# A change to a kernel

A Trainium2 kernel in Tile. Each change is traced through the code before it is run; then its result is given, and at the end why.

## The inputs

From the reference program:

~~~python
D_MODEL = 1024
BATCH = 1
SEQ = 128
DEPTH = 2
DEC_BATCH = 1
DEC_SEQ = 256
PAST_LEN = 128
GRID_W = 64
HEAD_DIM = 64
BRANCH_W = D_MODEL // 2
GLA_HEADS = 4
GLA_DV = BRANCH_W // GLA_HEADS
GLA_DK = GLA_DV // 2
GLA_LOWRANK = 16
GLA_TAU = 16.0
GLA_CHUNK = 32
SWA_Q_HEADS = BRANCH_W // HEAD_DIM
SWA_KV_HEADS = 2
SWA_GROUP = SWA_Q_HEADS // SWA_KV_HEADS
SWA_WINDOW = 128
SWA_BLOCK = 128
NA_HEADS = BRANCH_W // HEAD_DIM
NA_ROWS = 8
NA_COLS = 16
MLP_HIDDEN = 4 * D_MODEL
ROPE_BASE = 10000.0
EPS = 1e-6
Q_BLOCK = 128
SPLIT_SIZES = (
    GLA_HEADS * GLA_DK, GLA_HEADS * GLA_DK, GLA_HEADS * GLA_DV, GLA_HEADS * GLA_DV,
    GLA_LOWRANK, GLA_LOWRANK,
    SWA_Q_HEADS * HEAD_DIM, SWA_KV_HEADS * HEAD_DIM, SWA_KV_HEADS * HEAD_DIM,
    NA_HEADS * HEAD_DIM, NA_HEADS * HEAD_DIM, NA_HEADS * HEAD_DIM,
    D_MODEL, D_MODEL, D_MODEL,
)
IN_W = sum(SPLIT_SIZES)
kernel_name = "hybrid_prefix_diffusion_trunk_step"
~~~

The reference program's inputs, by name, type and shape:

~~~text
x_prompt: float32 [1, 128, 1024]
x_sample: float32 [1, 256, 1024]
state_gla: float32 [1, 2, 2, 4, 64, 128]
cache_swa_k: float32 [1, 2, 128, 2, 64]
cache_swa_v: float32 [1, 2, 128, 2, 64]
cache_na_k: float32 [1, 2, 128, 8, 64]
cache_na_v: float32 [1, 2, 128, 8, 64]
c: float32 [1, 1024]
c_ctx: float32 [1024]
w_mod: float32 [2, 1024, 6144]
b_mod: float32 [2, 6144]
norm1: float32 [2, 1024]
norm2: float32 [2, 1024]
w_in: float32 [2, 1024, 6944]
w_a2_f: float32 [2, 16, 256]
b_a_f: float32 [2, 256]
w_a2_b: float32 [2, 16, 256]
b_a_b: float32 [2, 256]
gla_onorm: float32 [2, 128]
qn_swa: float32 [2, 64]
kn_swa: float32 [2, 64]
sink_swa: float32 [2, 8]
qn_na: float32 [2, 64]
kn_na: float32 [2, 64]
rpb_na: float32 [2, 8, 15, 31]
w_pa: float32 [2, 512, 1024]
w_pb: float32 [2, 512, 1024]
w_pc: float32 [2, 512, 1024]
w_o: float32 [2, 1024, 1024]
w_fc1: float32 [2, 1024, 4096]
w_fc2: float32 [2, 4096, 1024]
~~~

## The kernel

This version passes the check below. Parts that the changes do not touch are left out, as marked.

~~~python
from contextlib import ExitStack
import numpy as np
import concourse.bass as bass
import concourse.tile as tile
from concourse import mybir
from concourse._compat import with_exitstack
F32 = mybir.dt.float32
F32R = mybir.dt.float32r
U8 = mybir.dt.uint8
I32 = mybir.dt.int32
AF = mybir.ActivationFunctionType
ALU = mybir.AluOpType
AX = mybir.AxisListType
D = 1024
KT = 8
T = 384
DEPTH = 2
HID = 4096
EPS = 1e-6
BIG = 1.0e30
LEVELS = (64, 32, 16, 8, 4, 2, 1)
OFF = dict(aq=0, ak=256, av=512, ar=1024, al=1536, bq=1568, bk=2080, bv=2208, cq=2336, ck=2848, cv=3360)
GOFF = dict(a=3872, b=4896, c=5920)
CONDS = ((0, slice(0, 128)), (1, slice(128, 384)))
_PAR = [("c", 16)]
# ... lines 26 to 28 left out
PAR = {}
# ... lines 30 to 33 left out
NPAR = _o
@with_exitstack
def trunk_kernel(ctx: ExitStack, tc: tile.TileContext, A: dict):
    nc = tc.nc
    PSUM = bass.MemoryType.PSUM
    pers = ctx.enter_context(tc.tile_pool(name="pers", bufs=1))
    wpool = ctx.enter_context(tc.tile_pool(name="wpool", bufs=3))
    small = ctx.enter_context(tc.tile_pool(name="small", bufs=4))
    npool = ctx.enter_context(tc.tile_pool(name="npool", bufs=1))
    pmm = ctx.enter_context(tc.tile_pool(name="pmm", bufs=4, space=PSUM))
    pbx = ctx.enter_context(tc.tile_pool(name="pbx", bufs=3, space=PSUM))
    pmd = ctx.enter_context(tc.tile_pool(name="pmd", bufs=1, space=PSUM))
    dram = ctx.enter_context(tc.tile_pool(name="dram", bufs=1, space=bass.MemoryType.DRAM))
    def act(out, in_, func=AF.Copy, **kw):
        nc.scalar.activation(out=out, in_=in_, func=func, **kw)
    def tt(out, a, b, op):
        nc.vector.tensor_tensor(out=out, in0=a, in1=b, op=op)
    def stt(out, a, s, b, op0, op1):
        nc.vector.scalar_tensor_tensor(out=out, in0=a, scalar=s, in1=b, op0=op0, op1=op1)
    def ts(out, a, s1, op0, s2=None, op1=None):
        if op1 is None:
            nc.vector.tensor_scalar(out, a, s1, None, op0=op0)
        else:
            nc.vector.tensor_scalar(out, a, s1, s2, op0=op0, op1=op1)
    def mm(out, lhsT, rhs, start=True, stop=True):
        nc.tensor.matmul(out, lhsT, rhs, start=start, stop=stop)
    def mid(ap, n):
        p, m = ap.shape
        return ap.rearrange("p (o m) -> p o m", o=1).to_broadcast([p, n, m])
    def last(ap, n):
        p, m = ap.shape
        return ap.rearrange("p (m o) -> p m o", o=1).to_broadcast([p, m, n])
    def load(name, shape, dt=F32):
        t = pers.tile(shape, dt, name=name)
        nc.sync.dma_start(out=t, in_=A[name])
        return t
    par = load("par", [128, NPAR])
    ident = load("ident", [128, 128])
    def P(n):
        return par[:, PAR[n]]
    xt = {}
    def alloc_x(ct):
        return pers.tile([128, T], F32, tag=f"x{ct}", name=f"x{ct}")
    xdram = dram.tile([D, T], F32, name="xdram")
    def load_x(ct, src):
        xt[ct] = alloc_x(ct)
        nc.sync.dma_start(out=xt[ct], in_=src[ct * 128:(ct + 1) * 128, :])
    for ct in range(KT):
        load_x(ct, A["x"])
    ones = pers.tile([128, 256], F32, name="ones")
    nc.vector.memset(ones, 1.0)
    sT = pers.tile([128, KT, 32], F32, name="sT")
    nc.gpsimd.memset(sT, 0.0)
    th = small.tile([128, 16], F32, tag="s16", name="th")
# ... lines 88 to 90 left out
    consts = {}
    def late_consts():
        consts["swam"] = load("swam", [128, 2, T])
        for name, shape in (("lvl", [128, len(LEVELS) * 128]), ("colok", [128, 64])):
            r = wpool.tile([128, 1024], F32, tag="raw", name="mraw", bufs=NRAW)[:, :shape[1]]
            nc.sync.dma_start(out=r, in_=A[name])
            consts[name] = pers.tile(shape, U8, name=name)
# ... lines 98 to 101 left out
        for i in range(2):
            t_ = pers.tile([128, 640], F32, name=f"tb{i}")
# ... lines 104 to 106 left out
    def rstd(ss, n, inv):
        xe = small.tile([128, 16], F32, tag="rx", name="rx")[:, :n]
        y = small.tile([128, 16], F32, tag="ry", name="ry")[:, :n]
        t = small.tile([128, 16], F32, tag="rt", name="rt")[:, :n]
        ts(xe, ss, inv, ALU.mult, EPS, ALU.add)
        ts(y.bitcast(I32), xe.bitcast(I32), -0.5, ALU.mult, 1597463007.0, ALU.add)
        ts(xe, xe, -0.5, ALU.mult)
        for _ in range(3):
            tt(t, y, y, ALU.mult)
            tt(t, t, xe, ALU.mult)
            stt(y, t, 1.5, y, ALU.add, ALU.mult)
        return y
    class Unit:
        alloc = None
        pre = None
        def __init__(self, srcs, comp, split=True, needs=()):
            self.srcs, self.comp, self.split, self.needs = srcs, comp, split, needs
        def load(self):
            if self.alloc:
                self.raw = self.alloc()
            else:
                self.raw = wpool.tile([128, 1024], F32, tag="raw", name="raw", bufs=NRAW)
            for dst, src in self.srcs:
                nc.sync.dma_start(out=dst(self.raw), in_=src)
        def cut(self):
            if not self.split:
                return
            self.hi = wpool.tile([128, 1024], F32R, tag="whi", name="whi", bufs=NHI)
            self.lo = wpool.tile([128, 1024], F32R, tag="wlo", name="wlo", bufs=NHI)
            n = self.n
            act(self.hi[:, :n], self.raw[:, :n])
            tt(self.lo[:, :n], self.raw[:, :n], self.hi[:, :n], ALU.subtract)
    units = []
    def add_unit(srcs, comp, n=1024, split=True, needs=()):
        u = Unit(srcs, comp, split, needs)
        u.n = n
        units.append(u)
    modcol = [pers.tile([128, 48, 2], F32, name=f"modcol{l}") for l in range(DEPTH)]
    a1 = [pers.tile([128, KT, 2], F32, name=f"a1_{l}") for l in range(DEPTH)]
    a2 = [pers.tile([128, KT, 2], F32, name=f"a2_{l}") for l in range(DEPTH)]
    g1 = [pers.tile([128, KT, 2], F32, name=f"g1_{l}") for l in range(DEPTH)]
    mdst = {}
    def mod_cols(l, acc, n, pt, dst, bias):
        for i in range(n):
            nc.tensor.transpose(pt[:, i, :], acc[:, i * 128:(i + 1) * 128], ident)
        v = pt.rearrange("p n (j r) -> p n r j", j=4)[:, :, 0:2, :]
        nc.vector.tensor_reduce(out=dst, in_=v, axis=AX.X, op=ALU.add)
        tt(dst, dst, last(bias, 2), ALU.add)
    def mod_units(l, cc, acc_alloc, raw_alloc=None):
        w = A["w_mod"][l].rearrange("(k p) n -> p k n", p=128)
        out = []
        for u in range(4):
            def comp(un, u=u):
                if u == 0:
                    mdst["ps"] = pmd.tile([128, 512], F32, tag="md", name="md")
# ... lines 162 to 166 left out
                if u == 3:
                    acc = acc_alloc()
                    act(acc, ps)
                    pc = pbx.tile([128, 4, 128], F32, tag="bx", name="pc")
# ... lines 171 to 183 left out
    def mod_first(kt, raws, acc_alloc):
        w = A["w_mod"][0].rearrange("(k p) n -> p k n", p=128)
        class U:
            needs, n, pre = (), 0, None
            def load(self):
                self.raw = []
                for s_ in range(2):
                    r = raws(s_)
                    nc.sync.dma_start(out=r, in_=w[:, :, s_ * D + kt * 128:s_ * D + kt * 128 + 128])
                    self.raw.append(r)
            def cut(self):
                pass
            def comp(self, _):
                ps = pmd.tile([128, 4, 128], F32, tag="md", name="md")
                for s_ in range(2):
                    for k in range(KT):
                        j = k % 4
                        mm(ps[32 * j:32 * j + 32, s_, :], sT[:, k, :], self.raw[s_][:, k, :], k < 4, k >= 4)
                acc = acc_alloc()[:, 0:256]
                act(acc, ps[:, 0:2, :].rearrange("p s n -> p (s n)"))
                m = modcol[0][:, 0:16, :].rearrange("p (s k) c -> p k s c", s=2)[:, kt]
                mod_cols(0, acc, 2, ps[:, 2:4, :], m, P("bm0")[:, 0:16].rearrange("p (s k) -> p k s", s=2)[:, kt])
                stt(a1[0][:, kt, :], m[:, 1, :], 1.0, P("n10")[:, kt:kt + 1].to_broadcast([128, 2]), ALU.add, ALU.mult)
        return U()
    nst = {}
    def norm_acc(ct):
        sq = npool.tile([128, T], F32, tag="nsq", name="nsq", bufs=2)
        act(sq, xt[ct], AF.Square)
        if ct == 0:
            nst["acc"] = npool.tile([128, T], F32, tag="nacc", name="nacc", bufs=1)
# ... lines 214 to 216 left out
        if ct < KT - 2:
            return
        src = nst["acc"] if ct == KT - 2 else sq
        ps = pbx.tile([128, 4], F32, tag="bx", name="nss")
        for t in range(3):
            mm(ps[:, t:t + 1], src[:, t * 128:(t + 1) * 128], ones[:, 0:1])
        if ct == KT - 2:
            nst["ss"] = small.tile([128, 4], F32, tag="nss", name="nsum", bufs=1)
            ts(nst["ss"][:, 0:3], ps[:, 0:3], 1.0 / D, ALU.mult, EPS, ALU.add)
        else:
            nst["ps"] = ps
    hs = {}
    def norm_head():
        n = small.tile([128, 16], F32, tag="nch", name="nch", bufs=1)
# ... lines 231 to 234 left out
        for _ in range(3):
            for c in range(3):
                c1 = slice(c, c + 1)
                stt(t[:, c1], y[:, c1], xh[:, c1], y[:, c1], ALU.mult, ALU.mult)
            stt(y, t, 1.5, y, ALU.add, ALU.mult)
        pr = pbx.tile([128, T], F32, tag="bx", name="nrs")
        for c in range(3):
            mm(pr[:, c * 128:(c + 1) * 128], y[:, c:c + 1].to_broadcast([128, 128]), ident)
        rs = npool.tile([128, T], F32, tag="nacc", name="nrb", bufs=1)
        act(rs, pr)
        nst["pr"], nst["rs"] = pr, rs
        hs["hh"] = pers.tile([128, KT, T], F32R, tag="hh", name="hh")
        hs["hl"] = pers.tile([128, KT, T], F32R, tag="hl", name="hl")
    def norm_kt(kt, sc, sh, halloc):
        hh, hl = hs["hh"][:, kt, :], hs["hl"][:, kt, :]
        u = npool.tile([128, T], F32, tag="nsq", name="nu", bufs=2)
        tt(u, xt[kt], nst["pr"] if kt == 0 else nst["rs"], ALU.mult)
        h = halloc()
        for c, s_ in CONDS:
            act(hh[:, s_], u[:, s_], AF.Identity, scale=sc[:, kt, c:c + 1], bias=sh[:, kt, c:c + 1])
            ts(h[:, s_], u[:, s_], sc[:, kt, c:c + 1], ALU.mult, sh[:, kt, c:c + 1], ALU.add)
        tt(hl, h, hh, ALU.subtract)
    tasks = []
    done = set()
    def spawn(name, gen):
        tasks.append((name, gen))
    def step(width=2):
        for name, gen in tasks[:width]:
            try:
                with tc.high_priority(offset=HP):
                    next(gen)
            except StopIteration:
                tasks.remove((name, gen))
                done.add(name)
    def drain(names):
        n = 0
        while not all(x in done for x in names):
            step()
            n += 1
            assert n < 100000
    def run(us, rate, la_load=4, la_cut=2):
        n = len(us)
        for i in range(-la_load, n):
            if i + la_load < n:
                us[i + la_load].load()
            if 0 <= i + la_cut < n and i + la_cut >= 0:
                us[i + la_cut].cut()
            if i >= 0:
                u = us[i]
                if u.needs:
                    drain(u.needs)
                if u.pre:
                    u.pre()
                u.comp(u)
                for _ in range(rate(i) if callable(rate) else rate):
                    step()
    def feat_units(w, c0, nk, xin, evac, first_needs=(), nc_=2):
        out = []
        stt_ = {}
        kk = 8 // nc_
        nu = nk // kk
        wid = 128 * nc_
        for u in range(nu):
            def comp(un, u=u):
                hh, hl = xin()
                for c in range(nc_):
                    if u == 0:
                        stt_[c] = pmm.tile([128, T], F32, tag="mm", name="mmf")
                    ps = stt_[c]
                    for i in range(kk):
                        kt = kk * u + i
                        a = i * wid + c * 128
                        wh, wl = un.hi[:, a:a + 128], un.lo[:, a:a + 128]
                        mm(ps, wh, hh(kt), kt == 0, False)
                        mm(ps, wh, hl(kt), False, False)
                        mm(ps, wl, hh(kt), False, kt == nk - 1)
                    if u == nu - 1:
                        evac(c, ps)
            src = w[u * kk * 128:(u + 1) * kk * 128, c0:c0 + wid].rearrange("(k p) n -> p k n", p=128)
            un = Unit([(lambda r: r.rearrange("p (k n) -> p k n", k=kk), src)], comp,
                      needs=first_needs if u == 0 else ())
            un.n = 1024
            out.append(un)
        return out
    def tok_units(l, pieces, evac):
# ... lines 320 to 323 left out
        for u in range(4):
            def comp(un, u=u):
                for t in range(3):
                    if u == 0:
                        stt_[t] = pmm.tile([128, 512], F32, tag="mm", name="mmt")
# ... lines 329 to 349 left out
    def h_in():
        hh, hl = hs["hh"], hs["hl"]
        return (lambda k: hh[:, k, :]), (lambda k: hl[:, k, :])
    def x_update(l, ct, ps, gate):
        for c, s in CONDS:
            stt(xt[ct][:, s], ps[:, s], gate[:, ct, c:c + 1], xt[ct][:, s], ALU.mult, ALU.add)
    def mixer(l, mp):
        M = {}
        us = []
        def mt(shape, tag, bufs, name, dt=F32):
            return mp.tile(shape, dt, tag=tag, name=name, bufs=bufs)
        def t2(name, n=512):
            return mt([128, 512], "t2", 4, name)[:, :n]
        def t3(name):
            return mt([128, 770], "t3", 6, name)
        def w25(name):
            return mt([128, 640], "w25", 4, name)
        def bx(shape, name):
            return pbx.tile(shape, F32, tag="bx", name=name)
# ... lines 369 to 382 left out
        def new_oT(m):
            M["oTh" + m] = mt([128, 4, T], "oTh", 2, "oTh", F32R)
            M["oTl" + m] = mt([128, 4, T], "oTl", 2, "oTl", F32R)
        def prep():
            kctx = t2("kctx", 128)
            nc.sync.dma_start(out=kctx, in_=A["cache_swa_k"][0, l].rearrange("t h d -> t (h d)"))
            nc.sync.dma_start(out=M["vB"][:, 3, :], in_=A["cache_swa_v"][0, l].rearrange("t h d -> t (h d)"))
            kc2 = t2("kc2")
            nc.sync.dma_start(out=kc2, in_=A["cache_na_k"][0, l].rearrange("t h d -> t (h d)"))
            nc.sync.dma_start(out=M["vC"][:, 3, :], in_=A["cache_na_v"][0, l].rearrange("t h d -> t (h d)"))
            rope = consts["rope"]
            tq = M["tq"]
            ts(M["gq"], P(f"qs{l}"), 0.125, ALU.mult)
            ts(M["gc"], P(f"qc{l}"), 0.125, ALU.mult)
            ts(M["on"], P(f"on{l}"), 0.5, ALU.mult)
            for i, (g, s) in enumerate(((P(f"qs{l}"), 0.125), (P(f"ks{l}"), 1.0))):
                gv = g.rearrange("p (a h e) -> p a h e", a=2, h=2)
                for t in range(2):
                    stt(tq[:, 2 * i, t, :], rope[:, 0, t, :], s, g, ALU.mult, ALU.mult)
                    sv = rope[:, 1, t, :].rearrange("p (a h e) -> p a h e", a=2, h=2)
                    ov = tq[:, 2 * i + 1, t, :].rearrange("p (a h e) -> p a h e", a=2, h=2)
                    for h in range(2):
                        stt(ov[:, :, h, :], sv[:, :, h, :], s, gv[:, :, 1 - h, :], ALU.mult, ALU.mult)
            yield
            ps = bx([128, 128], "pk")
            nc.tensor.transpose(ps, kctx, ident)
            act(M["kTB"][:, 384:512], ps)
            ps = bx([128, 4, 128], "pk")
            for j in range(4):
                nc.tensor.transpose(ps[:, j, :], kc2[:, j * 128:(j + 1) * 128], ident)
            act(M["kTC"][:, :, 128:256], ps)
            nc.vector.tensor_copy(M["kTC"][:, :, 512:640], M["kTC"][:, :, 128:256])
            yield
        def b_norm(t):
            a = qk[t]
            sq = t3("sq")[:, :640]
            act(sq, a, AF.Square)
            ss = small.tile([128, 16], F32, tag="ss", name="ss")
            nc.vector.tensor_reduce(out=ss[:, 0:10], in_=sq.rearrange("p (h d) -> p h d", d=64), axis=AX.X, op=ALU.add)
            yield
            y = rstd(ss[:, 0:10], 10, 1.0 / 64)
            a3 = a.rearrange("p (h d) -> p h d", d=64)
            tt(a3, a3, last(y, 64), ALU.mult)
            yield
            if t == 0:
                o = t3("bo")[:, :640]
                tt(o[:, :512].rearrange("p (j t d) -> p t j d", j=4, t=2), a[:, :512].rearrange("p (t j d) -> p t j d", t=2, j=4),
                   M["gq"].rearrange("p (o q d) -> p o q d", o=1, q=1).to_broadcast([128, 2, 4, 64]), ALU.mult)
                tt(o[:, 512:].rearrange("p (h d) -> p h d", d=64), a3[:, 8:10, :], mid(P(f"ks{l}"), 2), ALU.mult)
                nc.gpsimd.dma_start(out=A["o_swa_k"][l], in_=o[:, 512:])
                a = o
            else:
                o1, o2 = t3("o1")[:, :640], t3("o2")[:, :640]
                for i, (c0, nh) in enumerate(((0, 8), (512, 2))):
                    av = a[:, c0:c0 + nh * 64]
                    tC, tS = M["tq"][:, 2 * i, t - 1, :], M["tq"][:, 2 * i + 1, t - 1, :]
                    tt(o1[:, c0:c0 + nh * 64].rearrange("p (h d) -> p h d", d=64), av.rearrange("p (h d) -> p h d", d=64),
                       mid(tC, nh), ALU.mult)
                    a5 = av.rearrange("p (n a h e) -> p n a h e", a=2, h=2, e=16)
                    o5 = o2[:, c0:c0 + nh * 64].rearrange("p (n a h e) -> p n a h e", a=2, h=2, e=16)
                    s4 = tS.rearrange("p (o a h e) -> p o a h e", o=1, a=2, h=2)
                    for h in range(2):
                        tt(o5[:, :, :, h, :], a5[:, :, :, 1 - h, :], s4[:, :, :, h, :].to_broadcast([128, nh, 2, 16]), ALU.mult)
                v = "p (t j d) -> p t j d"
                tt(a[:, :512].rearrange("p (j t d) -> p t j d", j=4, t=2), o1[:, :512].rearrange(v, t=2, j=4),
                   o2[:, :512].rearrange(v, t=2, j=4), ALU.add)
                tt(a[:, 512:], o1[:, 512:], o2[:, 512:], ALU.add)
            yield
            ps = bx([128, 4, 128], "pq")
            for j in range(4):
                nc.tensor.transpose(ps[:, j, :], a[:, j * 128:(j + 1) * 128], ident)
            act(M["qTB"][:, :, t * 128:(t + 1) * 128], ps)
            ps = bx([128, 128], "pk")
            nc.tensor.transpose(ps, a[:, 512:], ident)
            act(M["kTB"][:, t * 128:(t + 1) * 128], ps)
            yield
        def c_norm(t, z, isk):
            ss = small.tile([128, 16], F32, tag="ss", name="ss")
            sq = t2("csq")
            act(sq, z, AF.Square)
            nc.vector.tensor_reduce(out=ss[:, 0:8], in_=sq.rearrange("p (h d) -> p h d", d=64), axis=AX.X, op=ALU.add)
            yield
            y = rstd(ss[:, 0:8], 8, 1.0 / 64)
            z3 = z.rearrange("p (h d) -> p h d", d=64)
            tt(z3, z3, last(y, 64), ALU.mult)
            yield
            if isk and t == 0:
                kn = t2("kn")
                tt(kn.rearrange("p (h d) -> p h d", d=64), z3, mid(P(f"kr{l}"), 8), ALU.mult)
                nc.gpsimd.dma_start(out=A["o_na_k"][l], in_=kn)
            c0 = (0, 256, 384)[t]
            dst, g = (M["kTC"][:, :, c0:c0 + 128], P(f"kc{l}")) if isk else (M["qTC"][:, :, t * 128:(t + 1) * 128], M["gc"])
            ps = bx([128, 4, 128], "pq")
            for j in range(4):
                nc.tensor.transpose(ps[:, j, :], z[:, j * 128:(j + 1) * 128], ident)
            act(dst, ps, AF.Identity, scale=g)
            yield
        def attn_prompt(m):
            qT = M["qT" + m]
            for half in range(2):
                r = slice(64 * half, 64 * half + 64)
                ps = bx([128, 4, 128], "sp")
                for j in range(4):
                    kk = M["kTB"][r, 0:128] if m == "B" else M["kTC"][r, j, 0:128]
                    mm(ps[:, j, :], qT[r, j, 0:128], kk)
                mx = small.tile([128, 8], F32, tag="mx", name="mx")
                nc.vector.tensor_reduce(out=mx[:, 0:4], in_=ps, axis=AX.X, op=ALU.max)
                if m == "B":
                    sk = P(f"sink{l}")[:, 4 * half:4 * half + 4]
                    tt(mx[:, 0:4], mx[:, 0:4], sk, ALU.max)
                ts(mx[:, 4:8], mx[:, 0:4], -1.0, ALU.mult)
                pr = t2("pr")
                pr3 = pr.rearrange("p (j k) -> p j k", j=4)
                dn = small.tile([128, 8], F32, tag="dn", name="dn")
                for j in range(4):
                    act(pr3[:, j, :], ps[:, j, :], AF.Exp, bias=mx[:, 4 + j:5 + j], accum_out=dn[:, j:j + 1])
                if m == "B":
                    tt(dn[:, 4:8], sk, mx[:, 0:4], ALU.subtract)
                    act(dn[:, 4:8], dn[:, 4:8], AF.Exp)
                    tt(dn[:, 0:4], dn[:, 0:4], dn[:, 4:8], ALU.add)
                yield
                nc.vector.reciprocal(dn[:, 0:4], dn[:, 0:4])
                tt(pr3, pr3, last(dn[:, 0:4], 128), ALU.mult)
                pp = bx([128, 4, 128], "pp")
                for j in range(4):
                    nc.tensor.transpose(pp[:, j, :], pr3[:, j, :], ident)
                pT = t2("pT").rearrange("p (j k) -> p j k", j=4)
                act(pT, pp)
                yield
                po = bx([128, 4, 128], "po")
                for j in range(4):
                    v = M["vB"][:, 0, r] if m == "B" else M["vC"][:, 0, (2 * j + half) * 64:(2 * j + half) * 64 + 64]
                    mm(po[r, j, :], v, pT[:, j, :])
                act(M["oTh" + m][r, :, 0:128], po[r])
                tt(M["oTl" + m][r, :, 0:128], po[r], M["oTh" + m][r, :, 0:128], ALU.subtract)
                yield
        def attn_pair(m, j):
            qT = M["qT" + m]
            pv = []
            for half in range(2):
                r = slice(64 * half, 64 * half + 64)
                h = j + 4 * half if m == "B" else 2 * j + half
                if m == "C":
                    stg = t2("stg", 384)
                    rp = A["rpb"]
                    for pr in range(2):
                        nc.sync.dma_start(
                            out=stg[64 * pr:64 * pr + 64, :].rearrange("p (j c) -> p j c", j=6),
                            in_=bass.AP(tensor=rp.tensor,
                                        offset=rp.offset + l * 64 * 3720 + h * 465 + (5 - pr) * 31 + 15,
                                        ap=[[3719, 64], [31, 6], [1, 64]]))
                    tb = consts["tb"][h % 2]
                    nc.vector.copy_predicated(out=tb[:, 128:512].rearrange("p (j c) -> p j c", j=6),
                                              mask=mid(consts["colok"], 6),
                                              data=stg.rearrange("p (j c) -> p j c", j=6))
                sc = t3("sc").rearrange("p (t k) -> p t k", t=2)
                mx = small.tile([128, 4], F32, tag="mx2", name="mx2")
                dn = small.tile([128, 2], F32, tag="dn2", name="dn2")
                for t in range(2):
                    ps = bx([128, T], "ps")
                    q = qT[r, j, 128 + 128 * t:256 + 128 * t]
                    if m == "B":
                        mm(ps, q, M["kTB"][r, 128:512])
                        nc.vector.tensor_tensor_reduce(
                            out=sc[:, t, 0:T], in0=ps, in1=consts["swam"][:, t, :], scale=1.0,
                            scalar=P(f"sink{l}")[:, h:h + 1], op0=ALU.add, op1=ALU.max, accum_out=mx[:, t:t + 1])
                    else:
                        o = 256 - 128 * t
                        mm(ps, q, M["kTC"][r, j, o:o + T])
                        o = 256 - 256 * t
                        nc.vector.tensor_tensor_reduce(
                            out=sc[:, t, 0:T], in0=ps, in1=tb[:, o:o + T], scale=1.0,
                            scalar=-3.0e38, op0=ALU.add, op1=ALU.max, accum_out=mx[:, t:t + 1])
                yield
                n = T
                if m == "B":
                    n = T + 1
                    nc.vector.tensor_copy(sc[:, :, T:T + 1], P(f"sink{l}")[:, h:h + 1].to_broadcast([128, 2]).rearrange("p (t o) -> p t o", o=1))
                ts(mx[:, 2:4], mx[:, 0:2], -1.0, ALU.mult)
                for t in range(2):
                    act(sc[:, t, 0:n], sc[:, t, 0:n], AF.Exp, bias=mx[:, 2 + t:3 + t], accum_out=dn[:, t:t + 1])
                nc.vector.reciprocal(dn, dn)
                for t in range(2):
                    ts(sc[:, t, 0:T], sc[:, t, 0:T], dn[:, t:t + 1], ALU.mult)
                yield
                pT = t3("pT")[:, :768].rearrange("p (c q) -> p c q", c=3)
                for t in range(2):
                    pp = bx([128, 3, 128], "pp")
                    for c in range(3):
                        s = c if (m == "B" or t == 0) else (c + 2) % 3
                        nc.tensor.transpose(pp[:, s, :], sc[:, t, c * 128:(c + 1) * 128], ident)
                    act(pT[:, :, t * 128:(t + 1) * 128], pp)
                pv.append((r, 64 * half if m == "B" else 64 * h, pT))
                yield
            po = bx([128, 256], "po")
            for c in range(3):
                for r, o, pT in pv:
# ... lines 580 to 583 left out
        def gla_pre():
            ps = bx([32, T], "pal")
            for t in range(3):
                nc.tensor.transpose(ps[:, t * 128:(t + 1) * 128], M["al"][:, t, :], ident)
# ... lines 588 to 592 left out
            FP = mt([128, 2, 2, T], "qTB", 1, "FP")
            e = []
            for d in range(2):
                e.append(t3("e")[:, :768].rearrange("p (a t) -> p a t", a=2))
                for p in range(2):
                    ps = bx([128, T], "pz")
                    i = 2 * d + p
                    mm(ps, wa2[:, i * 128:(i + 1) * 128], alT)
                    b = P(f"ba{l}")[:, i:i + 1]
                    act(e[d][:, p, :], ps, AF.Abs, bias=b)
                    ts(FP[:, d, p, :], ps, b, ALU.add, 0.0, ALU.min)
                    yield
            for d in range(2):
                act(e[d], e[d], AF.Exp, scale=-1.0)
            for d in range(2):
                act(e[d], e[d], AF.Ln, bias=1.0)
            yield
            tot = mt([128, 2], "tot", 1, "tot")
            for d in range(2):
                tt(e[d], FP[:, d], e[d], ALU.subtract)
                for p in range(2):
                    L = e[d][:, p, :]
                    F = FP[:, d, p, :]
                    for c0, n in ((0, 128), (128, 256)):
                        if d == 0:
                            nc.vector.tensor_tensor_scan(F[:, c0:c0 + n], ones[:, 0:n], L[:, c0:c0 + n], 0.0, op0=ALU.mult, op1=ALU.add)
                        else:
                            nc.vector.memset(F[:, c0:c0 + 1], 0.0)
                            nc.vector.tensor_tensor_scan(F[:, c0 + 1:c0 + n], ones[:, 0:n - 1], L[:, c0:c0 + n - 1], 0.0, op0=ALU.mult, op1=ALU.add)
                    if d == 1:
                        tt(tot[:, p:p + 1], F[:, T - 1:T], L[:, T - 1:T], ALU.add)
                yield
            M["FP"], M["tot"] = FP, tot
        def gla_main():
            qa, ka = M["aqk"][:, 0:2, :], M["aqk"][:, 2:4, :]
            FP = M["FP"]
            S0 = mt([128, 2, 4, 128], "vC", 1, "S0")
            nc.vector.memset(S0, 0.0)
            for d in range(2):
                for hp in range(2):
                    nc.sync.dma_start(
                        out=S0[64 * hp:64 * hp + 64, d].rearrange("d (g h) v -> h d g v", h=2)[hp],
                        in_=A["state_gla"][0, l, d].rearrange("(g h) d v -> h d g v", h=2)[hp])
            As5 = mt([128, 5, 2, 2, 128], "kTC", 1, "As")
            As = [As5[:, i] for i in range(3)]
            def products(Q, K, t, put, c0=0, s=None):
                s = t if s is None else s
                for hp in range(2):
                    ps = bx([128, 2, 128], "pA")
                    r = slice(64 * hp, 64 * hp + 64)
                    for g in range(2):
                        mm(ps[:, g, :], K[r, g, s * 128 - c0:s * 128 - c0 + 128], Q[r, g, t * 128 - c0:t * 128 - c0 + 128])
                    put(hp, ps)
            for t in range(3):
                products(qa, ka, t, lambda hp, ps: act(As[t][:, hp], ps, AF.Copy, scale=2.0))
                yield
            def decay(b):
                E = []
                nb = 768 // (2 * b)
                for d in range(2):
                    v = FP[:, d, :, :].rearrange("p a (n w) -> p (a n) w", w=2 * b)
                    ref = v[:, :, b - 1 + d:b + d].to_broadcast([128, nb, 2 * b])
                    dv = t3("dd")[:, :768].rearrange("p (n w) -> p n w", w=2 * b)
                    tt(dv, v, ref, ALU.subtract)
                    act(dv[:, :, 0:b], dv[:, :, 0:b], AF.Exp, scale=-1.0 / 16)
                    act(dv[:, :, b:], dv[:, :, b:], AF.Exp, scale=1.0 / 16)
                    E.append(dv)
                return E
            E = decay(LEVELS[0])
            yield
            for li, b in enumerate(LEVELS):
                Q, K = t3("Q")[:, :768], t3("K")[:, :768]
                Qv, Kv = (z.rearrange("p (n w) -> p n w", w=2 * b) for z in (Q, K))
                qv, kv = (z.rearrange("p a (n w) -> p (a n) w", w=2 * b) for z in (qa, ka))
                h1, h2 = slice(0, b), slice(b, 2 * b)
                tt(Qv[:, :, h2], qv[:, :, h2], E[0][:, :, h2], ALU.mult)
                tt(Qv[:, :, h1], qv[:, :, h1], E[1][:, :, h1], ALU.mult)
# ... lines 670 to 672 left out
                if li + 1 < len(LEVELS):
                    E = decay(LEVELS[li + 1])
                yield
                for t in range(3):
                    products(Q3, K3, t, lambda hp, ps: nc.vector.copy_predicated(
                        out=As[t][:, hp], mask=mid(consts["lvl"][:, li, :], 2), data=ps))
                    yield
            E = []
            for d in range(2):
                dd = t3("dd")[:, :512].rearrange("p (a t) -> p a t", a=2)
                v = FP[:, d, :, 128:T]
                tt(dd, v, v[:, :, 127 + d:128 + d].to_broadcast([128, 2, 256]), ALU.subtract)
                act(dd[:, :, 0:128], dd[:, :, 0:128], AF.Exp, scale=-1.0 / 16)
                act(dd[:, :, 128:], dd[:, :, 128:], AF.Exp, scale=1.0 / 16)
                E.append(dd)
            yield
            Q, K = (t3("Q")[:, :512].rearrange("p (a t) -> p a t", a=2) for _ in range(2))
# ... lines 690 to 701 left out
            QS = []
            for d in range(2):
# ... lines 704 to 706 left out
                else:
                    tb_ = small.tile([128, 2], F32, tag="tots", name="tots")
# ... lines 709 to 714 left out
            KS = t3("ks")[:, :512].rearrange("p (d a t) -> p d a t", d=2, a=2)
            fb = small.tile([128, 2], F32, tag="tots", name="fb")
# ... lines 717 to 742 left out
            for t in range(3):
                po = bx([128, 4, 128], "poA")
                for h in range(4):
                    hv = slice(h * 128, (h + 1) * 128)
                    mm(po[:, h, :], As[t][:, h % 2, h // 2, :], M["vA"][:, t, hv], True, t == 0)
                    if t:
                        c = slice((t - 1) * 128, t * 128)
                        mm(po[:, h, :], Ax[t][:, h % 2, h // 2, :], M["vA"][:, 3 - t, hv], False, False)
                        mm(po[:, h, :], QS[0][:, h // 2, c], S0[:, 0, h, :], False, False)
                        mm(po[:, h, :], QS[1][:, h // 2, c], S0[:, 1, h, :], False, True)
                sq = t2("osq")
                sq3 = sq.rearrange("p (h v) -> p h v", h=4)
                act(sq3, po, AF.Square)
                ss = small.tile([128, 16], F32, tag="ss", name="ss")
                nc.vector.tensor_reduce(out=ss[:, 0:4], in_=sq3, axis=AX.X, op=ALU.add)
                y = rstd(ss[:, 0:4], 4, 1.0 / 128)
                o = t2("on")
# ... lines 760 to 762 left out
                yield
                ps = bx([128, 4, 128], "poT")
                for h in range(4):
                    nc.tensor.transpose(ps[:, h, :], o[:, h * 128:(h + 1) * 128], ident)
                c = slice(t * 128, (t + 1) * 128)
                act(M["oThA"][:, :, c], ps, AF.Identity, scale=M["on"])
                stt(M["oTlA"][:, :, c], ps, M["on"], M["oThA"][:, :, c], ALU.mult, ALU.subtract)
                yield
        def after(names, gen):
            while not all(n in done for n in names):
                yield
            yield from gen
        N = lambda s: f"{s}.{l}"
        def ev_c0(t, ps):
            act(M["al"][:, t, :], ps[:, 0:32])
            nc.vector.tensor_copy(qk[t][:, 512:640], ps[:, 32:160])
            nc.vector.tensor_copy(M["vB"][:, t, :], ps[:, 160:288])
            if t == 0:
                nc.gpsimd.dma_start(out=A["o_swa_v"][l], in_=M["vB"][:, 0, :])
                spawn(N("prep"), prep())
            spawn(N(f"bn{t}"), b_norm(t))
            if t == 2:
                new_oT("B")
                spawn(N("aBp"), after([N("bn0"), N("prep")], attn_prompt("B")))
                for j in range(4):
                    spawn(N(f"aB{j}"), after([N(f"bn{i}") for i in range(3)] + [N("prep")], attn_pair("B", j)))
        def ev_cq(t, ps):
            if t == 0:
                drain([N(f"bn{i}") for i in range(3)])
            q = w25("cq")[:, :512]
            act(q, ps)
            spawn(N(f"cq{t}"), c_norm(t, q, False))
        def ev_ck(t, ps):
            if t == 0:
                drain([N(f"cq{i}") for i in range(3)])
            k = w25("ck")[:, :512]
            nc.vector.tensor_copy(k, ps)
            spawn(N(f"ck{t}"), c_norm(t, k, True))
        def ev_cv(t, ps):
            act(M["vC"][:, t, :], ps)
            if t == 0:
                nc.gpsimd.dma_start(out=A["o_na_v"][l], in_=M["vC"][:, 0, :])
            if t == 2:
                new_oT("C")
                spawn(N("aCp"), after([N("ck0")], attn_prompt("C")))
                for j in range(4):
                    spawn(N(f"aC{j}"), after([N(f"ck{i}") for i in range(3)], attn_pair("C", j)))
                spawn(N("gpre"), after([N("aBp")] + [N(f"aB{j}") for j in range(4)], gla_pre()))
        M["sr"] = {}
        def ev_ar(t, ps):
            s = t2("srt")
            act(s, ps, AF.Tanh, scale=0.5)
            M["sr"][t] = w25("sr")[:, :512]
            stt(M["sr"][t], s, 1.0, ps, ALU.add, ALU.mult)
        def ev_aqk(i, ps):
            if i == 0:
                M["aqk"] = mt([128, 4, T], "aqk", 1, "aqk")
            act(M["aqk"][:, i, :], ps, AF.Copy, scale=0.125 if i < 2 else 1.0)
        fps = {}
        for kt in range(KT):
            def comp(un, kt=kt):
                if kt == 0:
                    for c in range(4):
                        fps[c] = pmm.tile([128, T], F32, tag="mm", name="mmf")
                    for t in range(3):
                        fps[4 + t] = bx([128, 512], "mmt")
                hh, hl = hs["hh"][:, kt, :], hs["hl"][:, kt, :]
                for c in range(4):
                    wh, wl = un.hi[:, c * 128:(c + 1) * 128], un.lo[:, c * 128:(c + 1) * 128]
                    mm(fps[c], wh, hh, kt == 0, False)
                    mm(fps[c], wl, hh, False, False)
                    mm(fps[c], wh, hl, False, kt == KT - 1)
                    if kt == KT - 1:
                        ev_aqk(c, fps[c])
                for t in range(3):
                    c = slice(t * 128, (t + 1) * 128)
                    ps = fps[4 + t]
                    wh, wl = un.hi[:, 512:1024], un.lo[:, 512:1024]
                    mm(ps, hh[:, c], wh, kt == 0, False)
                    mm(ps, hh[:, c], wl, False, False)
                    mm(ps, hl[:, c], wh, False, kt == KT - 1)
                    if kt == KT - 1:
# ... lines 845 to 856 left out
        def ev_av(t, ps):
            act(M["vA"][:, t, :], ps)
        us += tok_units(l, [(OFF["av"], 512)], ev_av)
        def ev_ar2(t, ps):
            ev_ar(t, ps)
            if t == 2:
                spawn(N("gmain"), after([N("gpre"), N("aCp")] + [N(f"aC{j}") for j in range(4)], gla_main()))
# ... lines 864 to 868 left out
        def o_in(m):
            def f():
                hh, hl = M["oTh" + m.upper()], M["oTl" + m.upper()]
                return (lambda k: hh[:, k, :]), (lambda k: hl[:, k, :])
            return f
        def ev_gate(cp):
            def f(c, ps):
                thr[2 * cp + c] = mt([128, T], "thr", 2, "thr")
                act(thr[2 * cp + c], ps, AF.Tanh, scale=0.5)
            return f
# ... lines 879 to 906 left out
        def m_in():
            def g(i):
                return lambda k: mh["lo" if k < 4 else "hi"][i][:, k % 4, :]
            return g(0), g(1)
        def ev_o(cp):
            def f(c, ps):
                ct = 2 * cp + c
                x_update(l, ct, ps, g1[l])
                norm_acc(ct)
            return f
# ... lines 917 to 919 left out
    def mlp(l, fp):
        h2 = {}
        us = []
        def ev1(hp):
            def f(c, ps):
                if not h2:
                    h2["h"] = fp.tile([128, 32, T], F32R, tag="h2h", name="h2h", bufs=1)
                    h2["l"] = fp.tile([128, 32, T], F32R, tag="h2l", name="h2l", bufs=1)
                i = 2 * hp + c
                r = fp.tile([128, T], F32, tag="rl", name="rl", bufs=2)
                act(r, ps, AF.Relu)
                tt(r, r, r, ALU.mult)
                act(h2["h"][:, i, :], r)
                tt(h2["l"][:, i, :], r, h2["h"][:, i, :], ALU.subtract)
            return f
        def h2_in():
            return (lambda k: h2["h"][:, k, :]), (lambda k: h2["l"][:, k, :])
        def ev2(cp):
            def f(c, ps):
                ct = 2 * cp + c
                x_update(l, ct, ps, modcol[l][:, 40:48, :])
                if l == DEPTH - 1:
                    nc.gpsimd.dma_start(out=A["o_y"][ct * 128:(ct + 1) * 128, :], in_=xt[ct])
                else:
                    nc.gpsimd.dma_start(out=xdram[ct * 128:(ct + 1) * 128, :], in_=xt[ct])
                    norm_acc(ct)
            return f
        us += feat_units(A["w_fc1"][l], 0, KT, h_in, ev1(0), nc_=4)
        for u, un in enumerate(us):
            def pre(u=u):
                if u == 0:
                    norm_head()
                for kt in (2 * u, 2 * u + 1):
                    norm_kt(kt, a2[l], modcol[l][:, 24:32, :],
                            lambda: fp.tile([128, T], F32, tag="rl", name="nh", bufs=2))
            un.pre = pre
        for hp in range(2, 16):
# ... lines 957 to 960 left out
    def weave(us, extra, start, every):
        out = []
        extra = list(extra)
        for i, u in enumerate(us):
            out.append(u)
            if i >= start and (i - start) % every == 0 and extra:
                out.append(extra.pop(0))
        return out + extra
    import contextlib
    sched = tc.manual_schedule() if MANUAL else contextlib.nullcontext()
    with sched:
        for ct in range(KT):
            norm_acc(ct)
        for l in range(DEPTH):
            with tc.tile_pool(name=f"mix{l}", bufs=1) as mp:
                us = mixer(l, mp)
                if l == 0:
                    n = [0]
                    def raws(s_):
                        tag, b_, w_ = (("oTh", 2, 1536), ("oTl", 2, 1536), ("kTC", 1, 2560), ("vC", 1, 2048))[(0, 1, 0, 1, 2, 3)[n[0] % 6]]
                        n[0] += 1
                        return mp.tile([128, w_], F32, tag=tag, name="mraw", bufs=b_)[:, :1024].rearrange("p (k n) -> p k n", k=KT)
                    def acc():
                        return mp.tile([128, 512], F32, tag="t2", name="macc", bufs=4)
# ... lines 985 to 990 left out
                    def start():
                        norm_head()
                        pre0()
                        late_consts()
# ... lines 995 to 998 left out
                    us = mix + weave(us, ex, 2, 2)
                else:
                    norm_head()
                run(us, RATE)
            with tc.tile_pool(name=f"mlp{l}", bufs=1) as fp:
                us = mlp(l, fp)
                if l + 1 < DEPTH:
                    ex = []
                    for cc in range(12):
                        ex += mod_units(l + 1, cc, lambda: fp.tile([128, 512], F32, tag="macc", name="macc", bufs=1),
                                        lambda: fp.tile([128, 1024], F32, tag="mraw", name="mraw", bufs=2))
                    us = weave(us, ex, 4, 1)
                run(us, 0)
HP = 3000
MANUAL = False
NRAW = 3
NHI = 3
RATE = 3
def _consts():
    f = np.float32
    i = np.arange(128)
    swam = np.zeros((128, 2, 384), f)
    swam[:, 0, 128:256] = np.where(i[None, :] <= i[:, None], 0, -BIG)
    swam[:, 1, 0:128] = np.where(i[None, :] >= i[:, None], 0, -BIG)
    lvl = np.zeros((128, len(LEVELS), 128), f)
    for k, b in enumerate(LEVELS):
        blk = i // (2 * b)
        half = (i // b) % 2
        lvl[:, k, :] = (blk[:, None] == blk[None, :]) & (half[:, None] != half[None, :])
    cq = i % 64
    cs = np.clip(cq - 8, 0, 48)
    ck = np.arange(64)
    colok = ((ck[None, :] >= cs[:, None]) & (ck[None, :] < cs[:, None] + 16)).astype(f)
    n = np.arange(256)
    inv = (f(10000.0) ** (-np.arange(16, dtype=f) / f(16))).astype(f)
    ar = (n // 64).astype(f)[:, None] * inv[None, :]
    ac = (n % 64).astype(f)[:, None] * inv[None, :]
    cos = np.concatenate([np.cos(ar), np.cos(ar), np.cos(ac), np.cos(ac)], 1)
    sin = np.concatenate([-np.sin(ar), np.sin(ar), -np.sin(ac), np.sin(ac)], 1)
    rope = np.stack([cos, sin]).reshape(2, 2, 128, 64).transpose(2, 0, 1, 3).astype(f)
    return dict(ident=np.eye(128, dtype=f), swam=swam, lvl=lvl.reshape(128, -1), colok=colok, rope=rope)
def _layout(inputs):
    f = np.float32
# ... lines 1042 to 1045 left out
    def col(v):
        return v.reshape(-1, 128).T
    par[:, PAR["c"]] = np.stack([col(g["c_ctx"]), col(g["c"][0])], -1).reshape(128, 16)
    wa2 = np.zeros((DEPTH, 32, 512), f)
    for l in range(DEPTH):
# ... lines 1051 to 1053 left out
        par[:, PAR[f"bm{l}"]] = col(g["b_mod"][l])
        par[:, PAR[f"on{l}"]] = g["gla_onorm"][l][:, None]
        par[:, PAR[f"qc{l}"]] = np.tile(g["qn_na"][l], 2)[:, None]
        par[:, PAR[f"kc{l}"]] = np.tile(g["kn_na"][l], 2)[:, None]
        par[:, PAR[f"sink{l}"]] = g["sink_swa"][l][None, :]
        par[:, PAR[f"qs{l}"]] = g["qn_swa"][l][None, :]
        par[:, PAR[f"ks{l}"]] = g["kn_swa"][l][None, :]
# ... lines 1061 to 1070 left out
_OUTS = dict(o_y=(D, T), o_state=(DEPTH, 2, 4, 64, 128), o_swa_k=(DEPTH, 128, 128), o_swa_v=(DEPTH, 128, 128),
             o_na_k=(DEPTH, 128, 512), o_na_v=(DEPTH, 128, 512))
def _results(r):
    y = r["o_y"].T
    return (np.ascontiguousarray(y[None, :128]), np.ascontiguousarray(y[None, 128:]),
            r["o_state"][None],
            r["o_swa_k"].reshape(1, DEPTH, 128, 2, 64), r["o_swa_v"].reshape(1, DEPTH, 128, 2, 64),
            r["o_na_k"].reshape(1, DEPTH, 128, 8, 64), r["o_na_v"].reshape(1, DEPTH, 128, 8, 64))
def kernel(**inputs):
# ... lines 1080 to 1085 left out
    for k, a in _layout(inputs).items():
        arrays[f"in_{k}_dram"] = a
        aps[k] = nc.dram_tensor(f"in_{k}_dram", a.shape, _mybir.dt.from_np(a.dtype), kind="ExternalInput").ap()
    for k, s in _OUTS.items():
        aps[k] = nc.dram_tensor(f"out_{k}_dram", s, F32, kind="ExternalOutput").ap()
# ... lines 1091 to 1095 left out
~~~

## The check

Each version is built for the chip and then run in the instruction-level simulator with its race detector on. The run must end, and the outputs must be finite and agree with the reference within bounds. A version can fail by a data race, a semaphore race, a deadlock, NaN or inf, wrong values, a read of memory that it has not written, or a refusal by the build. The simulator fills memory that was never written with NaN and refuses most reads of bytes that still belong to an earlier tile. Tile gives a tile its slot at its first write; tiles of one tag take their slots in the order in which the code first writes them, while other ready work may be reordered; a deadlock over slots is found when the kernel is built.

## Change 1, to the kernel above

~~~diff
--- before.py
+++ after.py
@@ -256,10 +256,18 @@
         tt(hl, h, hh, ALU.subtract)
     tasks = []
     done = set()
-    def spawn(name, gen):
-        tasks.append((name, gen))
-    def step(width=2):
-        for name, gen in tasks[:width]:
+    fronts = set()
+    def spawn(name, gen, front=False):
+        if front:
+            k = 0
+            while k < len(tasks) and tasks[k][0] in fronts:
+                k += 1
+            tasks.insert(k, (name, gen))
+            fronts.add(name)
+        else:
+            tasks.append((name, gen))
+    def step(width=None):
+        for name, gen in tasks[:width or WIDTH]:
             try:
                 with tc.high_priority(offset=HP):
                     next(gen)
@@ -276,9 +284,11 @@
         n = len(us)
         for i in range(-la_load, n):
             if i + la_load < n:
-                us[i + la_load].load()
+                with tc.high_priority(offset=HL):
+                    us[i + la_load].load()
             if 0 <= i + la_cut < n and i + la_cut >= 0:
-                us[i + la_cut].cut()
+                with tc.high_priority(offset=HC):
+                    us[i + la_cut].cut()
             if i >= 0:
                 u = us[i]
                 if u.needs:
@@ -780,7 +790,7 @@
             if t == 0:
                 nc.gpsimd.dma_start(out=A["o_swa_v"][l], in_=M["vB"][:, 0, :])
                 spawn(N("prep"), prep())
-            spawn(N(f"bn{t}"), b_norm(t))
+            spawn(N(f"bn{t}"), b_norm(t), front=FRONT)
             if t == 2:
                 new_oT("B")
                 spawn(N("aBp"), after([N("bn0"), N("prep")], attn_prompt("B")))
@@ -791,13 +801,13 @@
                 drain([N(f"bn{i}") for i in range(3)])
             q = w25("cq")[:, :512]
             act(q, ps)
-            spawn(N(f"cq{t}"), c_norm(t, q, False))
+            spawn(N(f"cq{t}"), c_norm(t, q, False), front=FRONT)
         def ev_ck(t, ps):
             if t == 0:
                 drain([N(f"cq{i}") for i in range(3)])
             k = w25("ck")[:, :512]
             nc.vector.tensor_copy(k, ps)
-            spawn(N(f"ck{t}"), c_norm(t, k, True))
+            spawn(N(f"ck{t}"), c_norm(t, k, True), front=FRONT)
         def ev_cv(t, ps):
             act(M["vC"][:, t, :], ps)
             if t == 0:
@@ -1009,11 +1019,15 @@
                                         lambda: fp.tile([128, 1024], F32, tag="mraw", name="mraw", bufs=2))
                     us = weave(us, ex, 4, 1)
                 run(us, 0)
-HP = 3000
+HP = 0
+FRONT = True
+WIDTH = 4
+HC = 0
+HL = 0
 MANUAL = False
 NRAW = 3
 NHI = 3
-RATE = 3
+RATE = 2
 def _consts():
     f = np.float32
     i = np.arange(128)
~~~

### Trace

1. The hunks, in order.
   - `spawn` gains `front`. A front task is inserted after the front tasks already at the head of `tasks`. `step` now advances `WIDTH` tasks instead of 2.
   - `run` wraps `load` and `cut` in `tc.high_priority`.
   - `ev_c0`, `ev_cq` and `ev_ck` spawn `bn*`, `cq*`, `ck*` with `front=FRONT`.
   - Constants: `HP` 3000 to 0, `FRONT` True, `WIDTH` 4, `HC` and `HL` 0, `RATE` 3 to 2.
   - No shape, operand or index changes. What changes is the code order in which tiles of `t2` (4), `t3` (6), `bx` (3 PSUM slots) and the `small` tags are first written.

2. Are the new names bound before use? `WIDTH`, `HC`, `HL` and `FRONT` are module globals, read when the kernel is traced, as `HP` was. `tasks[:width or WIDTH]` makes a copy, so `tasks.remove` inside the loop is harmless. Stale entries of `fronts` do not matter, since only names still in `tasks` are tested.

3. Does the priority change remove an ordering? Offsets alter scheduling preference. Data edges still come from tile accesses, and no wait is deleted, so nothing here is unordered.

4. Can a front task overtake something that feeds it? `b_norm` reads `M["tq"]`, `M["gq"]`, which `prep()` writes. With `bn0, bn1, bn2, prep` in the list, width 4 runs all four once per step. In step 1 `prep` runs its first segment, with `ts(M["gq"], ...)` and the `tq` writes. The readers are in the third segment of `b_norm` (`M["gq"].rearrange`, `M["tq"][:, 2 * i, t - 1, :]`), run in step 3. The write is first by two steps. Had width stayed 2, `prep` would have been overtaken; with 4 it is not.

5. Slots while `b_norm` runs. `sq` is used within one segment. In step 3 `bo` is live into step 4, and `o1`, `o2` end in the segment that makes them. At most `bo` plus two are needed, against 6. `w25`: `qk[0..2]` and the first `cq` make four, and `ev_cq` drains `bn*` before its first `w25("cq")`. That holds.

6. `c_norm` takes `csq` from `t2` and finishes with it in the same segment. `attn_prompt` holds `pr` or `pT` across one yield. Four `t2` slots suffice.

7. `attn_pair` is the next consumer of `t3`. Per half: segment 1 writes `sc`; segment 2 does Exp and scaling; segment 3 transposes `sc` through two `pp` tiles into `pT`. `pv.append(...)` keeps `pT` until the `po` matmuls in segment 7. So from segment 4 on, a pair holds `pT0` and `sc1`. Two tasks at a time held 4 and peaked near 5. How many can be live with four?

8. Steps for layer 1, which calls `run(us, RATE)` with no woven mod units in its mixer. `tok_units` is partly left out, but `for u in range(4)` shows four units per piece. If the `cq` piece directly follows `c0` (that assembly is in left-out lines), 2 steps × 4 units = 8 steps separate `ev_c0` from `ev_cq`.
   - Steps 1 to 4: `bn0..2` segments 1 to 4; `prep` ends in step 3, and `aBp` enters the first four.
   - Step 5: `bn0..2` end; `aBp` sees `bn0` and `prep` done and runs segment 1.
   - Steps 6, 7, 8: `aBp` segments 2 to 4; `aB0`, `aB1`, `aB2` segments 1 to 3. Now three `pT0` are live, each `sc0` finished.
   - `ev_cq` puts `cq0..2` in front. Steps 9, 10, 11: `cq*` segments 1 to 3, `aBp` segments 5, 6 and its end.
   - Step 12: `cq0..2` end, and `aB0` runs segment 4: `sc1` of `aB0`. Live `t3`: 4.
   - Step 13: `aB0` segment 5; `aB1` segment 4 (5 live); `aB2` segment 4 (6 live); `aB3` segment 1 asks for a seventh.

9. Can that seventh tile get a slot? It waits for one of `pT0` ×3 or `sc1` ×3. A `pT0` is read last by `po` in segment 7, far later. The earliest candidate is `sc1` of `aB0`, released once its transposes in segment 6 (step 14) are done.

10. Do those transposes have PSUM? In step 13 `aB3` allocates `ps = bx([128, T], "ps")` for t = 0 and t = 1. `mm(ps, q, M["kTB"][r, 128:512])` fills both, but each is read only by `tensor_tensor_reduce(out=sc[:, t, 0:T], ...)`, which needs the missing `sc`. Two of three `bx` slots stay taken. Step 14's first `pp` takes the third. Its reader `act(pT[:, :, t * 128:...], pp)` writes a new `t3` tile, which in code order comes after `aB3`'s `sc` and cannot be first written before it. So the first `pp` is not released, and the second `pp` has no slot. The t = 1 transposes read `sc[:, 1, ...]`, so `sc1` of `aB0` stays live.

11. The cycle: `aB3.sc` waits for `aB0.sc1`; that waits for the second `pp`; that waits for a `bx` slot; the holders wait for `aB3.sc` (the two `ps`) and for `aB0`'s second `pT`, queued behind `aB3.sc`. Reordering ready work does not help, since the first writes within a tag keep code order.

12. Would layer 0 meet it first? It weaves extra units (`weave(us, ex, 2, 2)`), perhaps 12 steps between evacuations. Then `aB0..2` run to segment 7 beside `aBp`, and `aB3` starts in step 12 after their last use. With exactly three pairs in lockstep six are live; the next `pT` can take the slot of an `sc`, because two `pp` tiles fit in `bx`. That timing closes, so layer 0 may build. Had four pairs ever reached segment 4 together, eight would be live, which is worse.

13. Remaining places. The `C` tasks `aCp`, `aC0..2` start together and `aCp` ends one step before the pairs, so `aC3` begins after their last use; that is three pairs again. In `gla_main` the left-out lines hide some tiles, but it then runs with few partners. `raw`/`whi`/`wlo` keep their code order.

14. Weighing. No race, range or operand fault appears. The one fault found is a circular wait over `t3` and `bx` once a fourth pair starts while three hold `pT0` and `sc1`. It follows from printed counts, with the unit order between `c0` and `cq` as the sole unseen premise. The forecast is a slot deadlock found at build.

Verdict before the run: it deadlocks (chance of passing: 22 in 100).

### Result

The version deadlocked.

~~~text
DeadlockException: Deadlock detected!
Tile S0_9248 (needed by I-9249, InstMemset from kernel.py::640) is waiting for a slot of tag 'vC' of pool 'mix1' (bufs=1); all of that tag's slots are held by vC_7242.
Tile sc_8273 (needed by I-8307, InstTensorCopy from kernel.py::570) is waiting for a slot of tag 't3' of pool 'mix1' (bufs=6); all of that tag's slots are held by pT_8031, pT_8042, pT_8053, sc_8215, sc_8255, sc_8264.
Tile pp_8288 (needed by I-8289, InstMatmult from kernel.py::583) is waiting for a slot of tag 'bx' of pool 'pbx' (bufs=3); all of that tag's slots are held by pp_8283, ps_8276, ps_8279.
Tile whi_9430 (needed by I-9432, InstActivation from kernel.py::48) is waiting for a slot of tag 'whi' (without tag= or offset=, a tile's tag is its name) of pool 'wpool' (bufs=3); all of that tag's slots are held by whi_9273, whi_9322, whi_9378.
Tile raw_9482 (needed by I-9483, InstDMACopy from kernel.py::130) is waiting for a slot of tag 'raw' (without tag= or offset=, a tile's tag is its name) of pool 'wpool' (bufs=3); all of that tag's slots are held by raw_9319, raw_9376, raw_9428.
If the tiles on a line above must be live at the same time, raise bufs= for their tag or give some of them another tag.
  line 1105, in kernel: with _tile.TileContext(nc) as tc:
~~~

## Trying a fix

Steps 8 to 11 found it: pT_8031, pT_8042, pT_8053 and sc_8215, sc_8255, sc_8264 fill `t3` against sc_8273; ps_8276, ps_8279 and pp_8283 fill `bx` against pp_8288. `WIDTH = 4` admits the fourth pair, so the repair gates it on the first.

~~~diff
--- before.py
+++ after.py
@@ -796,5 +796,5 @@
                 spawn(N("aBp"), after([N("bn0"), N("prep")], attn_prompt("B")))
                 for j in range(4):
-                    spawn(N(f"aB{j}"), after([N(f"bn{i}") for i in range(3)] + [N("prep")], attn_pair("B", j)))
+                    spawn(N(f"aB{j}"), after([N(f"bn{i}") for i in range(3)] + [N("prep")] + [N(f"aB{i}") for i in range(j - 2)], attn_pair("B", j)))
         def ev_cq(t, ps):
             if t == 0:
@@ -817,5 +817,5 @@
                 spawn(N("aCp"), after([N("ck0")], attn_prompt("C")))
                 for j in range(4):
-                    spawn(N(f"aC{j}"), after([N(f"ck{i}") for i in range(3)], attn_pair("C", j)))
+                    spawn(N(f"aC{j}"), after([N(f"ck{i}") for i in range(3)] + [N(f"aC{i}") for i in range(j - 2)], attn_pair("C", j)))
                 spawn(N("gpre"), after([N("aBp")] + [N(f"aB{j}") for j in range(4)], gla_pre()))
         M["sr"] = {}
~~~

`range(j - 2)` is empty except for `j` 3, so `aB3` and `aC3` ask for `sc` only after `aB0` and `aC0` have written out their `po`. Three pairs hold six `t3` tiles, and two `pp` tiles fit in `bx`, so an `sc` can be released for the next `pT`. `aB0` stands before `aB3` in `tasks`, so the gate cannot starve. No space is added. The remaining risk is a later fault in layer 1, around `gpre` and `gmain`, that the deadlock hid. Chance of passing: 79 in 100.

The patched version passed the check.

The run confirms that with both gates the kernel builds and agrees with the reference in the simulator; it was not run on a chip. The patch cures the fault: the fourth pair no longer asks for a `t3` slot while the first three pairs hold all six. It gives up that pair's overlap with the first, while `WIDTH = 4` stays. The `aC3` gate was not tested alone, so its need is unproven. That `po` is written out before `aB0` ends was guessed at left-out lines.

## Why change 1 failed

The deciding rule, stated in the check, is that one tag's tiles are first written in code order and a slot comes at the first write. A later `pT` therefore cannot pass the fourth pair's `sc`. In the kernel before change 1, `width=2` protected the same lines: two pairs reach about 5 of 6.

On a chip. The build stops while the instructions are being ordered, so no program exists and nothing reaches a chip.

The trace in hindsight. Steps 7 to 11 decide it and hold. Recounting step 8 gives the same order, with `aB0` in segment 4 at step 12. Step 14 is false in calling the unit order "the sole unseen premise": the evacuation point inside `tok_units` is left out too, and step 8 counts from it. Step 12's "perhaps 12 steps" was a guess on left-out lines; of the per-layer pools the message names only `mix1`, which leaves layer 0 unblamed. Step 13's C-pair timing is not settled, since the patched version gates `aC3` as well.

To carry over. When a change raises how many generator tasks advance per step, add up per tag the tiles each task keeps across its yields, and check whether the work that would free a slot needs a slot of any tag, in SBUF or PSUM, that the waiting task holds or stands ahead for.
